# A change to a kernel

A Trainium2 kernel in Tile. Each change is traced through the code before it is run; then its result is given, and at the end why.

## The inputs

From the reference program:

~~~python
D_MODEL = 2048
BATCH = 1
SEQ = 512
DEPTH = 1
CHUNK = 64
MIX_WIDTH = D_MODEL
POOL_WIDTH = MIX_WIDTH // 2
POOL_WINDOWS = (2, 4, 8, 16)
POOL_GROUP = POOL_WIDTH // len(POOL_WINDOWS)
HGRN_WIDTH = MIX_WIDTH - POOL_WIDTH
HGRN_HEAD_DIM = 128
HGRN_HEADS = HGRN_WIDTH // HGRN_HEAD_DIM
IN_WIDTH = POOL_WIDTH + 4 * HGRN_WIDTH
D_FF = 4 * D_MODEL
EPS = 1e-6
kernel_name = "hybrid_pool_hgrn2_sandwich_block"
_drawn_inputs = setup_inputs
def setup_inputs(seed: int = 0) -> dict:
    key = jax.random.key(seed)
    ks = jax.random.split(key, 16)
    f32 = jnp.float32
    nrm = lambda k, s, sc: jax.random.normal(k, s, f32) * sc
    gain = lambda k, s: 1.0 + 0.05 * jax.random.normal(k, s, f32)
    return {
        "x": jax.random.normal(ks[0], (BATCH, SEQ, D_MODEL), f32),
        "w_in": nrm(ks[1], (DEPTH, D_MODEL, IN_WIDTH), D_MODEL ** -0.5),
        "pool_w": nrm(ks[2], (DEPTH, len(POOL_WINDOWS), POOL_GROUP, POOL_GROUP), POOL_GROUP ** -0.5),
        "pool_b": nrm(ks[3], (DEPTH, len(POOL_WINDOWS), POOL_GROUP), 0.02),
        "pool_scale": gain(ks[4], (DEPTH, POOL_WIDTH)),
        "lb_logits": nrm(ks[5], (DEPTH + 1, HGRN_WIDTH), 0.5),
        "hgrn_norm_w": gain(ks[6], (DEPTH, HGRN_WIDTH)),
        "w_out": nrm(ks[7], (DEPTH, MIX_WIDTH, D_MODEL), MIX_WIDTH ** -0.5),
        "norm_mix_pre": gain(ks[8], (DEPTH, D_MODEL)),
        "norm_mix_post": gain(ks[9], (DEPTH, D_MODEL)),
        "norm_mlp_pre": gain(ks[10], (DEPTH, D_MODEL)),
        "norm_mlp_post": gain(ks[11], (DEPTH, D_MODEL)),
        "w_mlp_in": nrm(ks[12], (DEPTH, D_MODEL, D_FF), D_MODEL ** -0.5),
        "w_mlp_out": nrm(ks[13], (DEPTH, D_FF, D_MODEL), D_FF ** -0.5),
    }
def setup_inputs(seed=0):
    import zlib
    import numpy as np
    out = dict(_drawn_inputs(seed))
    spreads = {}
    factors = {'pool_b': 5.34}
    for name, (base, spread) in spreads.items():
        noise = np.random.default_rng([zlib.crc32(name.encode()), seed]).standard_normal(out[name].shape)
        drawn = base * np.exp(spread * noise) if base else spread * noise
        out[name] = __import__('jax').numpy.asarray(drawn.astype(out[name].dtype))
    for name, factor in factors.items():
        out[name] = (out[name] * factor).astype(out[name].dtype)
    return out
~~~

## The kernel

This version passes the check below. Parts that the changes do not touch are left out, as marked.

~~~python
from contextlib import ExitStack
import concourse.bass as bass
import concourse.tile as tile
from concourse import mybir
from concourse.masks import make_identity
from concourse._compat import with_exitstack
F32 = mybir.dt.float32
F32R = mybir.dt.float32r
U32 = mybir.dt.uint32
AF = mybir.ActivationFunctionType
ALU = mybir.AluOpType
AX = mybir.AxisListType
PSUM = bass.MemoryType.PSUM
P = 128
T = 512
NT = T // P
D = 2048
DFF = 8192
# ... lines 19 to 23 left out
def hybrid_block(
    ctx: ExitStack,
# ... lines 26 to 37 left out
    norm_mlp_post: bass.AP,
    w_mlp_in: bass.AP,
    w_mlp_out: bass.AP,
    out: bass.AP,
):
    nc = tc.nc
    ctx.enter_context(tc.manual_schedule())
    x2d = x[0]
    out2d = out[0]
    w_in2 = w_in[0]
    w_out2 = w_out[0]
    w1 = w_mlp_in[0]
    w2 = w_mlp_out[0]
    const = ctx.enter_context(tc.tile_pool(name="const", bufs=1))
    small = ctx.enter_context(tc.tile_pool(name="small", bufs=2))
    pairs = ctx.enter_context(tc.tile_pool(name="pairs", bufs=6))
# ... lines 54 to 62 stand in the diff
    nc.gpsimd.memset(ones, 1.0)
    ones_r = const.tile([P, P], F32R, name="ones_r")
    nc.vector.tensor_copy(ones_r, ones)
    masks = {}
    for m in LEVELS[:-2]:
        nb = 64 // m
        mk = const.tile([P, nb, m], F32, name=f"mask{m}")
        nc.gpsimd.memset(mk, 1.0)
        nc.gpsimd.affine_select(out=mk, in_=mk, compare_op=ALU.is_ge, fill=0.0,
                                base=0, pattern=[[-2 * m, nb], [0, m]], channel_multiplier=1)
        nc.gpsimd.affine_select(out=mk, in_=mk, compare_op=ALU.is_ge, fill=0.0,
                                base=m - 1, pattern=[[2 * m, nb], [0, m]], channel_multiplier=-1)
        masks[m] = mk
    edge = {}
# ... lines 77 to 81 left out
    NV = 56
# ... lines 83 to 89 left out
    r0 = 0
    voff = {}
    for nm, ap in (("mpre", norm_mlp_pre), ("hnw", hgrn_norm_w),
                   ("pscale", pool_scale), ("lb0", lb_logits[0:1]), ("lb1", lb_logits[1:2])):
        n = ap.shape[1] // P
        nc.gpsimd.dma_start(vrows[r0:r0 + n, :], ap[0].rearrange("(r c) -> r c", c=P))
        voff[nm] = r0
        r0 += n
    nc.gpsimd.dma_start(vrows[r0:r0 + 8, :], pool_b[0].rearrange("g (r c) -> (g r) c", c=P))
    voff["pb"] = r0
    vec = const.tile([P, NV], F32, name="vec")
    def vcol(nm, i):
        return vec[:, voff[nm] + i:voff[nm] + i + 1]
    def vcols(nm, n):
        return vec[:, voff[nm]:voff[nm] + n]
    def rsqrt_tiny(dst, m_ap, n):
        s = small.tile([P, n], F32, name="rs_s")
        nc.scalar.activation(out=s, in_=m_ap, func=AF.Sqrt)
        nc.vector.reciprocal(out=dst, in_=s)
        t = small.tile([P, n], F32, name="rs_t")
        nc.vector.tensor_tensor(out=t, in0=dst, in1=dst, op=ALU.mult)
        nc.vector.tensor_tensor(out=t, in0=t, in1=m_ap, op=ALU.mult)
        nc.vector.tensor_scalar(out=t, in0=t, scalar1=-0.5, scalar2=1.5, op0=ALU.mult, op1=ALU.add)
        nc.vector.tensor_tensor(out=dst, in0=dst, in1=t, op=ALU.mult)
    def mean_eps(dst, ss, n):
        nc.vector.tensor_scalar(out=dst, in0=ss, scalar1=1.0 / n, scalar2=EPS, op0=ALU.mult, op1=ALU.add)
    def row_bcast(dst, col):
        dg = small.tile([P, NT, P], F32, tag="junk", name="rb_dg")
        nc.vector.tensor_tensor(out=dg, in0=ident.unsqueeze(1).to_broadcast([P, NT, P]),
                                in1=col.unsqueeze(2).to_broadcast([P, NT, P]), op=ALU.mult)
        yield 2
        ps = pss.tile([P, T], F32, tag="s", name="rb_ps")
        nc.tensor.matmul(ps, ones, dg.rearrange("p a b -> p (a b)"), start=True, stop=True)
        nc.scalar.copy(out=dst, in_=ps)
    class Clock:
        def __init__(self):
            self.tasks = []
        def add(self, gen, wait=0):
            self.tasks.append([wait, gen])
        def tick(self):
            for tk in list(self.tasks):
                if tk[0] > 0:
                    tk[0] -= 1
                if tk[0] == 0:
                    try:
                        tk[0] = next(tk[1])
                    except StopIteration:
                        self.tasks.remove(tk)
        def drain(self):
            while self.tasks:
                self.tick()
    clock = Clock()
# ... lines 142 to 148 stand in the diff
            return g
        next(g, None)
# ... lines 151 to 156 stand in the diff
        raw = wraw.tile([P, 4, 512], F32, tag="raw", name=f"wr{i}")
        src = ap[r:r + 512, c:c + 512].rearrange("(kt p) c -> p kt c", p=P)
        wtiles[i] = raw
        n = 4 // pieces
        for k in range(0, 4, n):
            nc.sync.dma_start(raw[:, k:k + n, :], src[:, k:k + n, :])
            yield
# ... lines 164 to 175 stand in the diff
            ks = slice(k, k + n)
            nc.scalar.copy(out=hi[:, ks, :], in_=raw[:, ks, :])
            nc.vector.tensor_tensor(out=lo[:, ks, :], in0=raw[:, ks, :], in1=hi[:, ks, :].bitcast(F32),
                                    op=ALU.subtract)
            if k + n < 4:
                yield
    def w_split(pieces=2):
# ... lines 183 to 191 stand in the diff
        i = unit_no[0]
        unit_no[0] += 1
        while wnext["split"] <= i:
            w_split()
            w_dma()
        return wtiles.pop(i)
    def block(bank, act, w, j, w_stationary, first, last, kts=range(4)):
        (ah, al), (wh, wl) = act, w
        js = slice(j * P, (j + 1) * P)
        for kt in kts:
            if w_stationary:
                ops = ((wh[:, kt, js], ah[:, kt, :]), (wh[:, kt, js], al[:, kt, :]),
                       (wl[:, kt, js], ah[:, kt, :]))
            else:
                ops = ((ah[:, kt, js], wh[:, kt, :]), (ah[:, kt, js], wl[:, kt, :]),
                       (al[:, kt, js], wh[:, kt, :]))
            for oi, (l, r) in enumerate(ops):
# ... lines 209 to 216 stand in the diff
            act = acts[ui]
            if banks is None:
                banks = new_banks(name)
            if feeder and ui == 0:
                sp = w_split_gen(4)
                feeder(0, 0)
                next(sp, None)
                w = take_unit()
                for kt in range(4):
                    if kt < 3:
                        feeder(0, kt + 1)
                        next(sp, None)
                    if kt == 2:
                        next(sp, None)
                        w_dma()
                        sp = w_split_gen(2)
                        next(sp, None)
                    for j in range(4):
                        block(banks[j], act, w, j, w_stationary, True, n == 1, kts=(kt,))
                    clock.tick()
                    if kt == 2:
                        next(sp, None)
                        w_dma()
                    if kt:
                        feeder(1, kt - 1)
                feeder(1, 3)
                continue
            w = take_unit()
            sp = w_split_gen(2)
            for j in range(4):
                block(banks[j], act, w, j, w_stationary, ui == 0, ui == n - 1)
                if ui == n - 1:
                    evac(j, banks[j])
                if feeder and ui < n - 1:
                    feeder(ui + 1, j)
                if j < 2:
                    next(sp, None)
                    if j == 1:
                        w_dma()
                clock.tick()
        if merge:
            ws = []
            for _ in range(merge):
                if wnext["split"] <= unit_no[0]:
                    w_split(4)
                    w_dma()
                ws.append(take_unit())
            if banks is None:
                banks = new_banks(name)
            for j in range(4):
                for k in range(merge):
                    ui = n - merge + k
                    block(banks[j], acts[ui], ws[k], j, w_stationary, ui == 0, ui == n - 1)
# ... lines 270 to 275 stand in the diff
        for u in range(4):
            wlist.append((w_in2, u * 512, c * 512))
    mix_rows = (1024, 0, 1536, 512)
    for n in range(4):
# ... lines 280 to 296 stand in the diff
    rbc = const.tile([P, T], F32, name="rbc")
    hg = tc.tile_pool(name="hg", bufs=1)
    hgp = hg.__enter__()
    xts = []
    for u in range(4):
        xt = hgp.tile([P, NT, 512], F32, tag=("Q", "K", "V", "ST")[u], name=f"xt{u}")
        src = x2d[:, u * 512:(u + 1) * 512].rearrange("(t p) c -> p t c", p=P)
        xts.append(xt)
        if u == 0:
            first_w = w_dma(4)
            for k in range(4):
                nc.sync.dma_start(xt[:, :, k * P:(k + 1) * P], src[:, :, k * P:(k + 1) * P])
                next(first_w, None)
        else:
            nc.sync.dma_start(xt, src)
        if u == 1:
            w_dma()
    def keep_warm(n):
        ps = pss.tile([P, P], F32, tag="s", name="warm_ps")
        for _ in range(n):
            nc.tensor.matmul(ps, ident, ones, start=True, stop=True)
    keep_warm(6)
    npre = const.tile([P, 16], F32, name="npre")
    pps = pss.tile([P, 512], F32, tag="s", name="pps")
    nc.tensor.transpose(out=pps[:, :16], in_=prow, identity=ident[:16, :16])
    nc.vector.tensor_copy(npre, pps[:, :16])
    def vec_task():
        vps = pss.tile([P, 512], F32, tag="s", name="vps")
        nc.tensor.transpose(out=vps[:, :NV], in_=vrows, identity=ident[:NV, :NV])
        nc.vector.tensor_copy(vec, vps[:, :NV])
        yield 1
    def feed(pair, kt, srcs, gain):
        ph, pl = pair
        ps = pss.tile([P, 512], F32, tag="s", name="fps")
        for t in range(NT):
            nc.tensor.transpose(out=ps[:, t * P:(t + 1) * P], in_=srcs[t], identity=ident)
        nc.scalar.activation(out=ph[:, kt, :], in_=ps, func=AF.Copy, scale=gain)
        nc.vector.scalar_tensor_tensor(out=pl[:, kt, :], in0=ps, scalar=gain, in1=ph[:, kt, :].bitcast(F32),
                                       op0=ALU.mult, op1=ALU.subtract)
    def feed_x(u, kt):
        feed(xT[u], kt, [xts[u][:, t, kt * P:(kt + 1) * P] for t in range(NT)], npre[:, u * 4 + kt:u * 4 + kt + 1])
    def norm1_task():
        for u in range(4):
            for t in range(NT):
                junk = small.tile([P, 512], F32, tag="junk", name="junk")
                nc.scalar.activation(out=junk, in_=xts[u][:, t, :], func=AF.Square,
                                     accum_out=ss_x[:, t, u:u + 1])
# ... lines 344 to 368 left out
    def pool_chunk(c, tags):
        st = {}
        UW = PAD + T
        def evac(j, bank):
            if j == 0:
                st["U"] = hgp.tile([P, 4, UW], F32, tag=tags[0], name=f"pu{c}")
                nc.gpsimd.memset(st["U"][:, :, 0:PAD], 0.0)
                st["pw"] = hgp.tile([P, 2, 2, 256], F32, tag="ST", name=f"pw{c}")
                nc.sync.dma_start(st["pw"], pool_w[0, 2 * c:2 * c + 2].rearrange("g (ct p) o -> p g ct o", p=P))
            nc.vector.tensor_tensor(out=st["U"][:, j, PAD:], in0=bank, in1=rbc, op=ALU.mult)
        def task():
            U = st["U"]
            A = hgp.tile([P, 4, UW], F32, tag=tags[1], name=f"pa{c}")
            B = hgp.tile([P, 4, UW], F32, tag=tags[2], name=f"pb{c}")
            def add(dst, src, sh, lo, sl):
                nc.vector.tensor_tensor(out=dst[:, sl, lo:], in0=src[:, sl, lo:], in1=src[:, sl, lo - sh:UW - sh],
                                        op=ALU.add)
# ... lines 386 to 396 left out
            def split(g, sl, s):
# ... lines 398 to 440 left out
    class Hgrn:
# ... lines 442 to 479 left out
                pr = small.tile([P, 512], F32, tag="junk", name="pr")
# ... lines 481 to 533 left out
        def merge(self, m, hp, ps):
            nb = 64 // m
            dst = self.ST[:, 2 * hp:2 * hp + 2].rearrange("p h w (b two i) -> p (h w) b two i", two=2, i=m)
            src = ps.rearrange("p (x b i) -> p x b i", b=nb, i=m)
# ... lines 538 to 541 left out
            else:
                mk = masks[m].bitcast(U32).unsqueeze(1).to_broadcast([P, 8, nb, m])
                nc.vector.copy_predicated(dst[:, :, :, 1, :], mk, src)
        def states(self):
            self.S = []
            kts = {}
            for h in range(5):
                if h < 4:
                    tp = pss.tile([P, NT, P], F32, tag="s", name="ktps")
# ... lines 551 to 554 left out
                if h:
# ... lines 556 to 560 left out
                    S = hgp.tile([P, 3, P], F32, tag=f"S{g}", name=f"S{self.c}_{g}")
# ... lines 562 to 568 left out
        def outputs(self):
            c = self.c
            ssh = small.tile([P, 4, NT], F32, name="ssh")
            for h in range(4):
                hs = slice(h * P, (h + 1) * P)
# ... lines 574 to 580 left out
                sq = small.tile([P, 512], F32, tag="junk", name="junk")
# ... lines 582 to 589 left out
            ph, pl = new_pair(f"mh{c}")
# ... lines 591 to 596 left out
            for h in range(4):
                ps = pss.tile([P, 512], F32, tag="s", name="ops")
                for w in range(NT):
                    nc.tensor.transpose(out=ps[:, w * P:(w + 1) * P], in_=self.G[:, w, h * P:(h + 1) * P],
                                        identity=ident)
                g = vcol("hnw", 4 * c + h)
                nc.scalar.activation(out=ph[:, h, :], in_=ps, func=AF.Copy, scale=g)
                nc.vector.scalar_tensor_tensor(out=pl[:, h, :], in0=ps, scalar=g, in1=ph[:, h, :].bitcast(F32),
                                               op0=ALU.mult, op1=ALU.subtract)
                yield 1
# ... lines 607 to 615 left out
    def chain(*gens):
        for g in gens:
            yield from g()
    clock.add(norm1_task(), 3)
    clock.add(vec_task(), 9)
    clock.add(lower_bound_task(), 14)
    for ci, c in enumerate(proj_order):
        gemm_group(f"pj{c}", xT, c not in (V0, V1, G0, G1), evacs[c],
                   feeder=feed_x if ci == 0 else None)
        if c == U0:
            clock.add(pt0(), 1)
        elif c == U1:
            clock.add(pt1(), 1)
        elif c in (F0, F1):
            clock.add(hgr[c == F1].gates(), 1)
        elif c in (G0, G1):
            clock.add(hgr[c == G1].outputs(), 1)
    class MixActs:
        order = (("h", 0), ("p", 0), ("h", 1), ("p", 1))
        def __len__(self):
            return 4
        def __getitem__(self, i):
            return mixp[self.order[i]]
    ss_m = const.tile([P, NT, 4], F32, name="ss_m")
# ... lines 640 to 649 stand in the diff
    def row_rstd(t):
        ss = small.tile([P, 1], F32, name="sst")
        m = small.tile([P, 1], F32, name="msq")
        y = small.tile([P, 1], F32, name="rt_y")
        r = small.tile([P, 1], F32, name="rt")
        nc.vector.tensor_reduce(out=ss, in_=ss_m[:, t, :], axis=AX.X, op=ALU.add)
        nc.scalar.activation(out=y, in_=ss, func=AF.Sqrt, scale=1.0 / D, bias=eps_t)
        mean_eps(m, ss, D)
        nc.vector.reciprocal(out=y, in_=y)
# ... lines 659 to 704 stand in the diff
                late_pools()
            yv = late["Y"][t][:, n * 512:(n + 1) * 512]
            junk = small.tile([P, 512], F32, tag="junk", name="junk")
            nc.scalar.activation(out=junk, in_=bank, func=AF.Square, accum_out=ss_m[:, t, n:n + 1])
            nc.vector.tensor_tensor(out=yv, in0=bank, in1=late["wpost"][:, n * 512:(n + 1) * 512], op=ALU.mult)
# ... lines 710 to 789 stand in the diff
    import numpy as np
    import concourse.bacc as bacc
    from concourse.bass_utils import run_bass_kernel_spmd
    nc = bacc.Bacc("TRN2", target_bir_lowering=False, num_devices=1)
    arrays, args = {}, []
    for name in _INS:
        a = np.ascontiguousarray(inputs[name])
        arrays[f"in_{name}"] = a
        args.append(nc.dram_tensor(f"in_{name}", a.shape, mybir.dt.from_np(a.dtype), kind="ExternalInput").ap())
    args.append(nc.dram_tensor("out_0", (1, T, D), F32, kind="ExternalOutput").ap())
    with tile.TileContext(nc) as tc:
        hybrid_block(tc, *args)
    r = run_bass_kernel_spmd(nc, [arrays], core_ids=[0])
    return r.results[0]["out_0"]
~~~

## The check

Each version is built for the chip and then run in the instruction-level simulator with its race detector on. The run must end, and the outputs must be finite and agree with the reference within bounds. A version can fail by a data race, a semaphore race, a deadlock, NaN or inf, wrong values, a read of memory that it has not written, or a refusal by the build. The simulator fills memory that was never written with NaN and refuses most reads of bytes that still belong to an earlier tile. Tile gives a tile its slot at its first write; tiles of one tag take their slots in the order in which the code first writes them, while other ready work may be reordered; a deadlock over slots is found when the kernel is built.

## Change 1, to the kernel above

~~~diff
--- before.py
+++ after.py
@@ -54,9 +54,11 @@
     wraw = ctx.enter_context(tc.tile_pool(name="wraw", bufs=2))
     wspl = ctx.enter_context(tc.tile_pool(name="wspl", bufs=2))
     dram = ctx.enter_context(tc.tile_pool(name="dram", bufs=1, space=bass.MemoryType.DRAM))
-    psg = ctx.enter_context(tc.tile_pool(name="psg", bufs=4, space=PSUM))
-    pss = ctx.enter_context(tc.tile_pool(name="pss", bufs=4, space=PSUM))
+    psg = ctx.enter_context(tc.tile_pool(name="psg", bufs=2, space=PSUM))
+    pss_pool = tc.tile_pool(name="pss", bufs=4, space=PSUM)
+    pss = pss_pool.__enter__()
     x2_dram = dram.tile([T, D], F32, name="x2_dram")
+    h1_dram = dram.tile([DFF // 512, 2, P, 4, 256], F32, name="h1_dram")
     ident = const.tile([P, P], F32, name="ident")
     make_identity(nc, ident)
     ones = const.tile([P, P], F32, name="ones")
@@ -142,7 +144,7 @@
     wlist = []
     wtiles = {}
     wnext = {"dma": 0, "split": 0}
-    w_home = {}
+    behind = {"dma": [], "split": []}
     def w_dma(pieces=1):
         g = w_dma_gen(pieces)
         if pieces > 1:
@@ -151,6 +153,8 @@
     def w_dma_gen(pieces):
         i = wnext["dma"]
         if i >= len(wlist):
+            if behind["dma"]:
+                behind["dma"].pop(0)()
             return
         wnext["dma"] += 1
         ap, r, c = wlist[i]
@@ -164,12 +168,13 @@
     def w_split_gen(pieces):
         i = wnext["split"]
         if i >= len(wlist):
+            if behind["split"]:
+                yield from behind["split"].pop(0)()
             return
         wnext["split"] += 1
         raw = wtiles[i]
-        pool, th, tl = w_home.get(i, (wspl, "hi", "lo"))
-        hi = pool.tile([P, 4, 512], F32R, tag=th, name=f"wh{i}")
-        lo = pool.tile([P, 4, 512], F32R, tag=tl, name=f"wl{i}")
+        hi = wspl.tile([P, 4, 512], F32R, tag="hi", name=f"wh{i}")
+        lo = wspl.tile([P, 4, 512], F32R, tag="lo", name=f"wl{i}")
         wtiles[i] = (hi, lo)
         n = 4 // pieces
         for k in range(0, 4, n):
@@ -183,9 +188,8 @@
         for _ in w_split_gen(pieces):
             pass
     def new_pair(nm):
-        h = pairs.tile([P, 4, 512], F32R, tag="ph", name=nm + "h")
-        l = pairs.tile([P, 4, 512], F32R, tag="pl", name=nm + "l")
-        return h, l
+        t = pairs.tile([P, 2, 4, 512], F32R, tag="pp", name=nm)
+        return t[:, 0], t[:, 1]
     unit_no = [0]
     late = {}
     def take_unit():
@@ -209,8 +213,9 @@
                 nc.tensor.matmul(bank, l, r, start=first and kt == 0 and oi == 0,
                                  stop=last and kt == 3 and oi == 2)
     def new_banks(name):
-        return [psg.tile([P, 512], F32, tag="g", name=f"{name}_{j}") for j in range(4)]
-    def gemm_group(name, acts, w_stationary, evac, feeder=None, merge=0):
+        g = [psg.tile([P, 2, 512], F32, tag="g", name=f"{name}_{j}") for j in range(2)]
+        return [g[j // 2][:, j % 2] for j in range(4)]
+    def gemm_group(name, acts, w_stationary, evac, feeder=None, merge=0, during=None):
         banks = None
         n = len(acts)
         for ui in range(n - merge):
@@ -270,6 +275,8 @@
                     if ui == n - 1:
                         evac(j, banks[j])
                     clock.tick()
+                    if during:
+                        during(j, k)
     U0, U1, Q0, Q1, F0, F1, V0, V1, G0, G1 = range(10)
     proj_order = (U0, F0, Q0, V0, G0, F1, Q1, V1, G1, U1)
     for c in proj_order:
@@ -280,17 +287,6 @@
         for r in mix_rows:
             wlist.append((w_out2, r, n * 512))
     NC = DFF // 512
-    def add_in(c):
-        for u in range(4):
-            wlist.append((w1, u * 512, c * 512))
-    add_in(0)
-    for c in range(NC):
-        if c + 1 < NC:
-            add_in(c + 1)
-        for n in range(4):
-            if c == NC - 1:
-                w_home[len(wlist)] = (pairs, "ph", "pl")
-            wlist.append((w2, c * 512, n * 512))
     xT = [new_pair(f"xT{u}") for u in range(4)]
     ss_x = const.tile([P, NT, 4], F32, name="ss_x")
     rstd1 = const.tile([P, NT], F32, name="rstd1")
@@ -640,10 +636,11 @@
     def late_pools():
         clock.drain()
         hg.__exit__(None, None, None)
-        yp = ctx.enter_context(tc.tile_pool(name="yp", bufs=1))
-        tp2 = ctx.enter_context(tc.tile_pool(name="tp2", bufs=2))
-        late["tp2"] = tp2
-        late["Y"] = [yp.tile([P, D], F32, name=f"Y{t}") for t in range(NT)]
+        yp = ctx.enter_context(tc.tile_pool(name="yp", bufs=2))
+        tp2 = ctx.enter_context(tc.tile_pool(name="tp2", bufs=3))
+        late["tp2"], late["yp"] = tp2, yp
+        ys = [yp.tile([P, 2, D], F32, tag="Y", name=f"Y{k}") for k in range(2)]
+        late["Y"] = [ys[t // 2][:, t % 2, :] for t in range(NT)]
         late["wpost"] = tp2.tile([P, D], F32, tag="big", bufs=1, name="wpost")
         nc.gpsimd.dma_start(late["wpost"], norm_mix_post[0:1, :].broadcast_to([P, D]))
         nc.scalar.mul(late["wpost"], late["wpost"], -0.5)
@@ -659,46 +656,43 @@
         nc.vector.scalar_tensor_tensor(out=r, in0=y, scalar=m, in1=y, op0=ALU.mult, op1=ALU.mult)
         nc.vector.scalar_tensor_tensor(out=r, in0=r, scalar=3.0, in1=y, op0=ALU.subtract, op1=ALU.mult)
         return r
-    h2 = []
     ss2 = const.tile([P, NT, 4], F32, name="ss2")
     rstd2 = const.tile([P, NT], F32, name="rstd2")
     def residual_task(t):
         Y = late["Y"]
-        if t == 0:
-            h2.extend(new_pair(f"h2{u}") for u in range(4))
         rt = row_rstd(t)
         for u in range(4):
             us = slice(u * 512, (u + 1) * 512)
             yv = Y[t][:, us]
             nc.vector.scalar_tensor_tensor(out=yv, in0=yv, scalar=rt, in1=late["xr", t][:, us],
                                            op0=ALU.mult, op1=ALU.add)
-            if t == 3:
-                yield 1
+            if t >= 2 and u == 1:
+                yield 2
         nc.gpsimd.dma_start(x2_dram[t * P:(t + 1) * P, :], Y[t])
-        if t < 3:
+        if t < 2:
             yield 3
             row_square(t)
-    def feed_h(u, kt):
-        Y = late["Y"]
-        c = u * 512 + kt * P
-        feed(h2[u], kt, [Y[t][:, c:c + P] for t in range(NT)], vcol("mpre", u * 4 + kt))
     def row_square(t):
         for u in range(4):
             junk = small.tile([P, 512], F32, tag="junk", name="junk")
             nc.scalar.activation(out=junk, in_=late["Y"][t][:, u * 512:(u + 1) * 512], func=AF.Square,
                                  accum_out=ss2[:, t, u:u + 1])
     def norm2_task():
-        row_square(3)
-        yield 1
+        for t in (2, 3):
+            row_square(t)
+            yield 1
         ssr = small.tile([P, NT], F32, name="ssr")
         nc.vector.tensor_reduce(out=ssr, in_=ss2, axis=AX.X, op=ALU.add)
         mean_eps(ssr, ssr, D)
         rsqrt_tiny(rstd2, ssr, NT)
         yield from row_bcast(rbc, rstd2)
-    def load_xr(t):
-        xr = pairs.tile([P, D], F32, tag="ph" if t < 2 else "pl", name=f"xr{t}")
-        nc.gpsimd.dma_start(xr, x2d[t * P:(t + 1) * P, :])
-        late["xr", t] = xr
+        late["rbc2"] = True
+    def load_xr(i):
+        xr = pairs.tile([P, 2, D], F32, tag="pp", name=f"xr{i}")
+        for k in range(2):
+            t = 2 * i + k
+            nc.gpsimd.dma_start(xr[:, k], x2d[t * P:(t + 1) * P, :])
+            late["xr", t] = xr[:, k]
     def evac_mix(n):
         def f(t, bank):
             if n == 0 and t == 0:
@@ -710,80 +704,407 @@
             if n == 3:
                 clock.add(residual_task(t), 0)
         return f
+    NP = DFF // 1024
+    ORDER = (1, 2, 5, 3, 6, 7, 4)
+    slots = [(g, i, q) for g in range(2 * NP) for i in ORDER for q in range(2)]
+    X, YZ, HI, LO, A = {}, {}, {}, {}, {}
+    def w_block(g, a, b, q):
+        if g < NP:
+            w, r0, c0 = w1, (2 * (a - 1) + q) * 512, (2 * g + b - 1) * 512
+        else:
+            w, r0, c0 = w2, (2 * (g - NP) + a - 1) * 512, (2 * q + b - 1) * 512
+        return w[r0:r0 + 512, c0:c0 + 512].rearrange("(kt p) c -> p kt c", p=P)
+    def load_x(x):
+        if x < 4 * NP:
+            nc.sync.dma_start(X[x % 3], w_block(x // 2, 1, 1, x % 2))
+    def load_yz(n):
+        if n < 8 * NP:
+            g, k = divmod(n, 4)
+            nc.sync.dma_start(YZ[n % 2], w_block(g, 2, 1 + k // 2, k % 2))
+    def split_gen(k):
+        if k >= len(slots):
+            return
+        g, i, q = slots[k]
+        x, n = 2 * g + q, 4 * g + q + (0 if i == 2 else 2)
+        raw, hi, lo = X[x % 3] if i in (1, 5, 6, 4) else YZ[n % 2], HI[k % 2], LO[k % 2]
+        for h in range(2):
+            ks = slice(2 * h, 2 * h + 2)
+            nc.scalar.copy(out=hi[:, ks, :], in_=raw[:, ks, :])
+            nc.vector.tensor_tensor(out=lo[:, ks, :], in0=raw[:, ks, :], in1=hi[:, ks, :].bitcast(F32),
+                                    op=ALU.subtract)
+            if h == 0:
+                yield
+        more = {1: (1, 2), 5: (2, 2), 6: (2, 1), 3: (1, 2)}.get(i)
+        if more:
+            nc.gpsimd.dma_start(raw, w_block(g, *more, q), accum_op=ALU.add)
+        elif i == 4:
+            load_x(x + 3)
+        else:
+            load_yz(n + 2)
+    def w_split_all(k):
+        for _ in split_gen(k):
+            pass
+    def begin_x(x):
+        X[x] = wraw.tile([P, 4, 512], F32, tag="raw", name=f"X{x}")
+        load_x(x)
+    def new_act(i, pool=None, tag="pp"):
+        A[i] = (pool or pairs).tile([P, 2, 8, 256], F32R, tag=tag, name=f"a{i}")
+    def split_in(i, q, src, neg=False):
+        a = A[i][:, :, 4 * q:4 * q + 4]
+        if neg:
+            nc.scalar.activation(out=a[:, 0], in_=src, func=AF.Copy, scale=-1.0)
+            nc.vector.scalar_tensor_tensor(out=a[:, 1], in0=src, scalar=-1.0, in1=a[:, 0].bitcast(F32),
+                                           op0=ALU.mult, op1=ALU.subtract)
+        else:
+            nc.scalar.copy(out=a[:, 0], in_=src)
+            nc.vector.tensor_tensor(out=a[:, 1], in0=src, in1=a[:, 0].bitcast(F32), op=ALU.subtract)
+    def to_sum(dst, src, op):
+        nc.vector.tensor_tensor(out=dst, in0=dst, in1=src, op=op)
+    RM = {}
+    def raw_in(tp, kh, q):
+        if (tp, kh) == (2, 2):
+            if q not in RM:
+                RM[q] = tp2.tile([P, 4, 256], F32, tag="tmp", bufs=3, name=f"A22{q}")
+            return RM[q]
+        return RM[tp, kh][:, 4 * q:4 * q + 4]
+    def feed_in(tp, u, engine):
+        dst = raw_in(tp, 1 + u // 2, u % 2)
+        for k2 in range(2):
+            ps = pss.tile([P, 2, 256], F32, tag="s", name="fps")
+            for k in range(2):
+                c = u * 512 + (2 * k2 + k) * P
+                for t in range(2):
+                    nc.tensor.transpose(out=ps[:, k, t * P:(t + 1) * P],
+                                        in_=late["Y"][2 * tp - 2 + t][:, c:c + P], identity=ident)
+            g0 = u * 4 + 2 * k2
+            if engine == "act":
+                for k in range(2):
+                    nc.scalar.activation(out=dst[:, 2 * k2 + k], in_=ps[:, k], func=AF.Copy,
+                                         scale=vcol("mpre", g0 + k))
+            else:
+                gain = vec[:, voff["mpre"] + g0:voff["mpre"] + g0 + 2].unsqueeze(2).to_broadcast([P, 2, 256])
+                nc.vector.tensor_tensor(out=dst[:, 2 * k2:2 * k2 + 2], in0=ps, in1=gain, op=ALU.mult)
+    def during_mix(j, k):
+        if (j, k) == (2, 1):
+            for x in range(2):
+                if x not in X:
+                    begin_x(x)
+            yx = pairs.tile([P, 2, 2048], F32, tag="pp", name="YX")
+            X[2], YZ[1] = (yx[:, h].rearrange("p (a b) -> p a b", a=4) for h in range(2))
+            ru = pairs.tile([P, 2, 8, 256], F32, tag="pp", name="RU")
+            RM[1, 1] = yx[:, 0].rearrange("p (a b) -> p a b", a=8)
+            RM[2, 1], RM[1, 2] = ru[:, 0], ru[:, 1]
+            load_yz(1)
+            new_act(1)
+            feed_in(1, 0, "act")
+            split_in(1, 0, raw_in(1, 1, 0))
+        elif (j, k) == (3, 0):
+            HI[0] = wspl.tile([P, 4, 512], F32R, tag="hi", name="mh0")
+            LO[0] = wspl.tile([P, 4, 512], F32R, tag="lo", name="ml0")
+            w_split_all(0)
+    behind["dma"] = [lambda: begin_x(0), lambda: begin_x(1)]
     for n in range(4):
         if n == 2:
-            for t in range(NT):
-                load_xr(t)
-        gemm_group(f"om{n}", MixActs(), False, evac_mix(n), merge=2 if n == 3 else 0)
-    clock.add(norm2_task(), 4)
-    keep_warm(12)
-    h1 = {}
-    def evac_in(c):
-        def f(j, bank):
-            if j == 0:
-                h1[c] = new_pair(f"h1_{c}")
-            ph, pl = h1[c]
-            r = late["tp2"].tile([P, 512], F32, tag="tmp", bufs=2, name="r")
-            nc.vector.scalar_tensor_tensor(out=r, in0=bank, scalar=0.0, in1=rbc, op0=ALU.max, op1=ALU.mult)
-            nc.scalar.activation(out=r, in_=r, func=AF.Square)
-            nc.scalar.copy(out=ph[:, j, :], in_=r)
-            nc.vector.tensor_tensor(out=pl[:, j, :], in0=r, in1=ph[:, j, :].bitcast(F32), op=ALU.subtract)
-        return f
-    def evac_out(c, n):
-        def f(t, bank):
-            yv = late["Y"][t][:, n * 512:(n + 1) * 512]
-            if c == 0:
-                nc.scalar.copy(out=yv, in_=bank)
+            load_xr(0)
+            load_xr(1)
+        last = n == 3
+        gemm_group(f"om{n}", MixActs(), False, evac_mix(n), merge=2 if last else 0,
+                   during=during_mix if last else None)
+    tp2, yp = late["tp2"], late["yp"]
+    YZ[0] = tp2.tile([P, 4, 512], F32, tag="big", bufs=1, name="YZ0")
+    load_yz(0)
+    HI[1] = wspl.tile([P, 4, 512], F32R, tag="hi", name="mh1")
+    LO[1] = wspl.tile([P, 4, 512], F32R, tag="lo", name="ml1")
+    ps_in = [psg.tile([P, 2, 512], F32, tag="g", name=f"mi{k}") for k in range(2)]
+    PA, PG = ps_in[0:1], ps_in[1:2]
+    def spl(i, q, tp, kh, neg=False):
+        return lambda: split_in(i, q, raw_in(tp, kh, q), neg)
+    def acc(dst, src, op, q):
+        return lambda: to_sum(raw_in(*dst, q), raw_in(*src, q), op)
+    def s7(q):
+        return acc((1, 1), (2, 1), ALU.subtract, q)
+    def s1(q):
+        return acc((2, 1), (2, 2), ALU.subtract, q)
+    def s2(q):
+        return acc((2, 2), (1, 1), ALU.add, q)
+    def s3(q):
+        return acc((1, 2), (2, 2), ALU.subtract, q)
+    def feed_step(tp, u, engine):
+        return lambda: feed_in(tp, u, engine)
+    plan = {
+        0: ([feed_step(1, 1, "act"), spl(1, 1, 1, 1)], [feed_step(1, 2, "dve")]),
+        1: ([lambda: new_act(2), spl(2, 0, 1, 2)], [feed_step(1, 3, "act")]),
+        2: ([spl(2, 1, 1, 2), feed_step(2, 0, "dve")], [feed_step(2, 2, "act"), s7(0)]),
+        3: ([lambda: new_act(5), s1(0), spl(5, 0, 2, 1), feed_step(2, 1, "dve")], [feed_step(2, 3, "act"), s7(1), lambda: clock.add(norm2_task(), 0)]),
+        4: ([s1(1), spl(5, 1, 2, 1), lambda: new_act(4), spl(4, 0, 2, 2)], [s2(0), s3(0)]),
+        5: ([lambda: new_act(6, yp, "Y"), spl(6, 0, 2, 2, True), lambda: new_act(3, yp, "Y"), spl(3, 0, 1, 2)],
+            [spl(4, 1, 2, 2), s2(1), s3(1)]),
+        6: ([spl(3, 1, 1, 2)], [spl(6, 1, 2, 2, True)]),
+        8: ([lambda: new_act(7), spl(7, 0, 1, 1)], []),
+        9: ([spl(7, 1, 1, 1)], []),
+        10: ([lambda: load_x(2)], []),
+    }
+    def products_in(k, hook):
+        g, i, q = slots[k]
+        main = PA if i in (1, 6, 7, 4) else PG
+        a, hi, lo = A[i], HI[k % 2], LO[k % 2]
+        first = i in (1, 2, 5) and q == 0
+        mk = [(m, kt) for m in range(4) for kt in range(4)]
+        if k == 0:
+            mk.sort(key=lambda x: x[1])
+        for n, (m, kt) in enumerate(mk):
+            r = a[:, :, 4 * q + kt]
+            ms = slice(m * P, (m + 1) * P)
+            st, sp = first and kt == 0, q == 1 and kt == 3
+            if g:
+                o = main[m // 2][:, m % 2].rearrange("p (a b) -> p a b", a=2)
+                nc.tensor.matmul(o, hi[:, kt, ms], r, start=st, stop=False, skip_group_check=True)
+                nc.tensor.matmul(o[:, 0], lo[:, kt, ms], r[:, 0], start=False, stop=sp, skip_group_check=True)
             else:
-                nc.vector.tensor_tensor(out=yv, in0=yv, in1=bank, op=ALU.add)
-        return f
-    gemm_group("mi0", h2, True, evac_in(0), feeder=feed_h)
-    for c in range(NC - 1):
-        gemm_group(f"mi{c + 1}", h2, True, evac_in(c + 1))
-        for n in range(4):
-            gemm_group(f"mo{c}_{n}", [h1[c]], False, evac_out(c, n))
-    c = NC - 1
-    tp2, Y = late["tp2"], late["Y"]
-    wpost2 = tp2.tile([P, D], F32, tag="big", bufs=1, name="wpost2")
-    nc.gpsimd.dma_start(wpost2, norm_mlp_post[0:1, :].broadcast_to([P, D]))
-    nc.scalar.mul(wpost2, wpost2, -0.5)
-    ws = [take_unit() for _ in range(4)]
-    xr = []
-    for t in range(3):
-        if t < 2:
-            xr.append(pairs.tile([P, D], F32, tag=("ph", "pl")[t], name=f"xs{t}"))
-        else:
-            xr.append(tp2.tile([P, D], F32, tag="xr", bufs=1, name=f"xs{t}"))
-        nc.sync.dma_start(xr[t], x2_dram[t * P:(t + 1) * P, :])
-    for t in range(NT):
-        if t == 3:
-            xr.append(pairs.tile([P, D], F32, tag="ph", name="xs3"))
-            nc.sync.dma_start(xr[3], x2_dram[3 * P:4 * P, :])
-            yw = pairs.tile([P, D], F32, tag="pl", name="yw")
-        banks = new_banks(f"mo{c}_{t}")
-        for n in range(4):
-            block(banks[n], h1[c], ws[n], t, False, True, True)
-            us = slice(n * 512, (n + 1) * 512)
-            if t:
-                if n == 0:
-                    rt = row_rstd(t - 1)
-                yv = Y[t - 1][:, us]
-                nc.vector.scalar_tensor_tensor(out=yv, in0=yv, scalar=rt, in1=wpost2[:, us],
-                                               op0=ALU.mult, op1=ALU.mult)
-                nc.gpsimd.tensor_tensor(out=yv, in0=yv, in1=xr[t - 1][:, us], op=ALU.add)
-                nc.sync.dma_start(out2d[(t - 1) * P:t * P, us], yv)
-            yv = Y[t][:, us]
-            nc.vector.tensor_tensor(out=yv, in0=yv, in1=banks[n], op=ALU.add)
-            junk = small.tile([P, 512], F32, tag="junk", name="junk")
-            nc.scalar.activation(out=junk, in_=yv, func=AF.Square, accum_out=ss_m[:, t, n:n + 1])
-            if t == 3:
-                nc.vector.tensor_tensor(out=yw[:, us], in0=yv, in1=wpost2[:, us], op=ALU.mult)
-    rt = row_rstd(3)
-    for n in range(4):
-        us = slice(n * 512, (n + 1) * 512)
-        nc.vector.scalar_tensor_tensor(out=Y[3][:, us], in0=yw[:, us], scalar=rt, in1=xr[3][:, us],
-                                       op0=ALU.mult, op1=ALU.add)
-        nc.sync.dma_start(out2d[3 * P:4 * P, us], Y[3][:, us])
+                o = main[0][:, m // 2, (m % 2) * 256:(m % 2) * 256 + 256]
+                for oi, (l, x) in enumerate(((hi, 0), (hi, 1), (lo, 0))):
+                    nc.tensor.matmul(o, l[:, kt, ms], r[:, x], start=st and oi == 0 and m % 2 == 0,
+                                     stop=sp and oi == 2, skip_group_check=True)
+            if n % 4 == 3:
+                hook(n // 4)
+    tmp = {}
+    def new_tmp(i):
+        tmp[i] = tp2.tile([P, 4, 256], F32, tag="tmp", bufs=3, name=f"t{i}")
+    def finish_in(i, tp, c):
+        t = tmp[i]
+        rb = rbc[:, (tp - 1) * 256:tp * 256].unsqueeze(1).to_broadcast([P, 4, 256])
+        nc.vector.scalar_tensor_tensor(out=t, in0=t, scalar=0.0, in1=rb, op0=ALU.max, op1=ALU.mult)
+        nc.scalar.activation(out=t, in_=t, func=AF.Square)
+        nc.gpsimd.dma_start(h1_dram[c, tp - 1], t)
+    def evac_in(k, h):
+        g, i, q = slots[k]
+        if q == 0:
+            return
+        def half(banks, s_):
+            if s_ is None:
+                return banks[0][:, h].rearrange("p (a b) -> p a b", a=2)
+            return banks[h][:, :, s_ * 256:(s_ + 1) * 256]
+        def add(j, banks, sign=ALU.add, parts=(0, 1)):
+            t = tmp[j][:, 2 * h:2 * h + 2]
+            for s_ in (parts if g else (None,)):
+                nc.vector.tensor_tensor(out=t, in0=t, in1=half(banks, s_), op=sign)
+        def take(j, banks):
+            nc.scalar.copy(out=tmp[j][:, 2 * h:2 * h + 2], in_=half(banks, 0 if g else None))
+            if g:
+                add(j, banks, parts=(1,))
+        if h == 0 and i in (1, 5, 6, 4):
+            new_tmp(i)
+        if i == 1:
+            take(1, PA)
+        elif i == 2:
+            add(1, PG)
+        elif i == 5:
+            take(5, PG)
+        elif i == 6:
+            take(6, PA)
+            t = tmp[6][:, 2 * h:2 * h + 2]
+            nc.vector.tensor_tensor(out=t, in0=half(PG, 0 if g else None), in1=t, op=ALU.subtract)
+            if g:
+                add(6, PG, parts=(1,))
+        elif i == 7:
+            add(5, PA, ALU.subtract)
+        elif i == 4:
+            take(4, PA)
+        if h == 1:
+            if i == 2:
+                ends.append(lambda: finish_in(1, 1, 2 * g))
+            elif i == 6:
+                ends.append(lambda: finish_in(6, 1, 2 * g + 1))
+            elif i == 7:
+                ends.append(lambda: finish_in(5, 2, 2 * g + 1))
+            elif i == 4:
+                ends.append(lambda: finish_in(4, 2, 2 * g))
+    ends = []
+    M = {}
+    n_in = 14 * NP
+    last_in = n_in - 14
+    def begin_out(d):
+        if d == 1:
+            M["r"] = pairs.tile([P, 2, 2, 4, 256], F32, tag="pp", name="r")
+            load_r(0)
+        elif d == 3:
+            M["12"] = pairs.tile([P, 2, 2, 4, 256], F32R, tag="pp", name="o12")
+            AO[1], AO[2] = M["12"][:, 0], M["12"][:, 1]
+        elif d == 5:
+            M["y1"] = yp.tile([P, 2, D], F32, tag="Y", name="YT1")
+        elif d == 7:
+            t = pairs.tile([P, 2, 2, 4, 256], F32R, tag="pp", name="o53")
+            AO[5], AO[3] = t[:, 0], t[:, 1]
+        elif d == 9:
+            t = pairs.tile([P, 2, 2, 4, 256], F32R, tag="pp", name="o67")
+            AO[6], AO[7] = t[:, 0], t[:, 1]
+        elif d == 11:
+            M["y2"] = pairs.tile([P, 2, D], F32, tag="pp", name="YT2")
+        elif d == 13:
+            t = pairs.tile([P, 2, 2, 4, 256], F32R, tag="pp", name="o4")
+            AO[4] = t[:, 0]
+    AO = {}
+    def load_r(p):
+        if p < NP:
+            for h in range(2):
+                nc.sync.dma_start(M["r"][:, h].rearrange("p a j t -> p a (j t)"),
+                                  h1_dram[2 * p + h].rearrange("a p j t -> p a (j t)"))
+    def r_block(tp, kh):
+        return M["r"][:, kh - 1, tp - 1]
+    def split_a(i, src):
+        a = AO[i]
+        nc.scalar.copy(out=a[:, 0], in_=src)
+        nc.vector.tensor_tensor(out=a[:, 1], in0=src, in1=a[:, 0].bitcast(F32), op=ALU.subtract)
+    SO = {}
+    def sum_a(dst, a, b, op):
+        if dst not in SO:
+            SO[dst] = tp2.tile([P, 4, 256], F32, tag="tmp", bufs=3, name=f"S{dst}")
+        nc.vector.tensor_tensor(out=SO[dst], in0=a if a is not None else SO[1 - dst],
+                                in1=b if b is not None else SO[1 - dst], op=op)
+    def act_steps(p):
+        return [
+            (1, 2, lambda: split_a(1, r_block(1, 1))),
+            (2, 4, lambda: split_a(2, r_block(1, 2))),
+            (0, 0, lambda: sum_a(0, r_block(2, 1), r_block(2, 2), ALU.subtract)),
+            (5, 6, lambda: split_a(5, SO[0])),
+            (0, 0, lambda: sum_a(1, None, r_block(1, 1), ALU.subtract)),
+            (0, 0, lambda: sum_a(0, r_block(1, 2), None, ALU.add)),
+            (3, 8, lambda: split_a(3, SO[0])),
+            (6, 10, lambda: split_a(6, SO[1])),
+            (0, 0, lambda: sum_a(1, r_block(1, 1), r_block(2, 1), ALU.subtract)),
+            (7, 12, lambda: split_a(7, SO[1])),
+            (4, 14, lambda: (split_a(4, r_block(2, 2)), load_r(p + 1))),
+        ]
+    pend = []
+    for p in range(NP):
+        for n, (i, free, f) in enumerate(act_steps(p)):
+            pend.append((p, i, f, n_in + 14 * p + max(free - 14, -8 + n)))
+    ready = set()
+    def run_pend(k, most=2):
+        for _ in range(most):
+            if pend and pend[0][3] <= k:
+                p, i, f, _at = pend.pop(0)
+                f()
+                if i:
+                    ready.add((p, i))
+    for k in range(n_in):
+        g = slots[k][0]
+        before, amid = plan.get(k, ([], []))
+        def hook(n):
+            if n == 0:
+                while ends and "rbc2" in late:
+                    ends.pop(0)()
+            if n == 1:
+                for f in amid:
+                    f()
+                evac_in(k, 0)
+        w_split_all(k + 1)
+        for f in before:
+            f()
+        products_in(k, hook)
+        evac_in(k, 1)
+        run_pend(k, 1)
+        clock.tick()
+        if k >= last_in:
+            begin_out(k - last_in)
+        if k == 13:
+            assert "rbc2" in late
+            pss_pool.__exit__(None, None, None)
+            psm = ctx.enter_context(tc.tile_pool(name="psm", bufs=1, space=PSUM, reuse_waits="tile"))
+            ps_mo = [psm.tile([P, 2, 512], F32, name=f"mo{q}") for q in range(2)]
+            PA, PG = ps_in[::-1], ps_mo
+    while ends:
+        ends.pop(0)()
+    al, ga = ps_mo, ps_in[::-1]
+    def products(k):
+        g, i, q = slots[k]
+        bank = (al if i in (1, 6, 7, 4) else ga)[q]
+        a, hi, lo = AO[i], HI[k % 2], LO[k % 2]
+        hk = [(h, kt) for kt in range(4) for h in range(2)]
+        if k == len(slots) - 1:
+            hk.sort()
+        for h, kt in hk:
+            ts = slice(h * P, (h + 1) * P)
+            for oi, (l, r) in enumerate(((0, hi), (0, lo), (1, hi))):
+                nc.tensor.matmul(bank[:, h, :], a[:, l, kt, ts], r[:, kt, :],
+                                 start=i in (1, 2, 5) and kt == 0 and oi == 0,
+                                 stop=kt == 3 and oi == 2, skip_group_check=True)
+    TARGET = {1: (1, 1, 1), 2: (1, 1, 1), 5: (2, 2, 1), 3: (1, 2, 1), 6: (1, 2, -1), 7: (2, 2, -1), 4: (2, 1, 1)}
+    FIRST, LAST = (1, 5, 3, 4), (2, 6, 7, 4)
+    def y_rows(t):
+        return M["y1" if t < 2 else "y2"][:, t % 2]
+    def evac_out(k):
+        g, i, q = slots[k]
+        bank = (al if i in (1, 6, 7, 4) else ga)[q]
+        tp, b, sign = TARGET[i]
+        n = 2 * q + b - 1
+        cs = slice(n * 512, (n + 1) * 512)
+        yv = M["y1" if tp == 1 else "y2"][:, :, cs]
+        if g == NP and i in FIRST:
+            nc.scalar.copy(out=yv, in_=bank)
+            return
+        final = g == 2 * NP - 1 and i in LAST
+        end = k == len(slots) - 1
+        parts = [slice(h, h + 1) for h in range(2)] if end else [slice(0, 2)]
+        for hs in parts:
+            nc.vector.tensor_tensor(out=yv[:, hs], in0=yv[:, hs], in1=bank[:, hs],
+                                    op=ALU.add if sign > 0 else ALU.subtract)
+            if not final:
+                continue
+            for h in range(hs.start, hs.stop):
+                t = 2 * tp - 2 + h
+                junk = small.tile([P, 512], F32, tag="junk", name="junk")
+                nc.scalar.activation(out=junk, in_=yv[:, h], func=AF.Square, accum_out=ss_m[:, t, n:n + 1])
+            if end:
+                yw = M["yw"][:, hs]
+            else:
+                yw = yv
+            wp = M["wpost"][:, cs].unsqueeze(1).to_broadcast([P, hs.stop - hs.start, 512])
+            nc.vector.tensor_tensor(out=yw if end else yw[:, hs], in0=yv[:, hs], in1=wp, op=ALU.mult)
+            if end:
+                for f in finish_steps(2 + hs.start):
+                    f()
+    def finish_steps(t):
+        rt = []
+        y = y_rows(t)
+        def part(c0, c1):
+            src = M["yw"][:, t % 2] if t >= 2 and c0 == 1024 else y[:, c0:c1]
+            nc.vector.scalar_tensor_tensor(out=y[:, c0:c1], in0=src, scalar=rt[0], in1=M["xs", t][:, c0:c1],
+                                           op0=ALU.mult, op1=ALU.add)
+            nc.sync.dma_start(out2d[t * P:(t + 1) * P, c0:c1], y[:, c0:c1])
+        return [lambda: (rt.append(row_rstd(t)), part(0, 1024)), lambda: part(1024, 1536), lambda: part(1536, 2048)]
+    def load_xs(t, tl):
+        M["xs", t] = tl
+        nc.sync.dma_start(tl, x2_dram[t * P:(t + 1) * P, :])
+    def flat(tl):
+        return tl.rearrange("p a b c -> p (a b c)")
+    base = len(slots) - 14
+    steps = []
+    for k in range(n_in, len(slots)):
+        g, i, q = slots[k]
+        assert (g - NP, i) in ready
+        products(k)
+        w_split_all(k + 1)
+        run_pend(k)
+        d = k - base
+        if d == -1:
+            M["wpost"] = X[2].rearrange("p a b -> p (a b)")
+            nc.sync.dma_start(M["wpost"], norm_mlp_post[0:1, :].broadcast_to([P, D]))
+        elif d == 0:
+            nc.scalar.mul(M["wpost"], M["wpost"], -0.5)
+        elif d == 4:
+            assert not pend
+            xa, xb = M["r"], M["12"].bitcast(F32)
+            for t in range(4):
+                load_xs(t, flat((xa if t < 2 else xb)[:, t % 2]))
+            M["yw"] = tp2.tile([P, 2, 512], F32, tag="tmp", bufs=3, name="yw")
+        evac_out(k)
+        if d == 9:
+            for t in range(2):
+                steps.extend(finish_steps(t))
+        for _ in range(2):
+            if steps and d < 13:
+                steps.pop(0)()
 _INS = ['x', 'w_in', 'pool_w', 'pool_b', 'pool_scale', 'lb_logits', 'hgrn_norm_w', 'w_out',
         'norm_mix_pre', 'norm_mix_post', 'norm_mlp_pre', 'norm_mlp_post', 'w_mlp_in', 'w_mlp_out']
 def kernel(**inputs):
~~~

### Trace

1. The hunks in order.
- Pools: `psg` goes to 2 bufs of two-bank tiles, and `pss` is closed by hand. `h1_dram` is added.
- `w_dma_gen`/`w_split_gen`: past the end of `wlist` they call `behind`. `w_home` goes.
- `new_pair`: one 16 KiB tile of tag `pp` replaces the tags `ph` and `pl`.
- `new_banks`: two tiles of two banks. `gemm_group` gains `during`.
- `wlist` loses the MLP units. `late_pools` makes `yp` two tiles of tag `Y` and `tp2` tag `tmp` with 3 bufs.
- Residual and norm2 tasks get new waits. `load_xr` fills two `pp` tiles.
- The MLP becomes a seven-product scheme over 224 slots, with new holders `X`, `YZ`, `HI`, `LO`, `A`, `AO`, `M`.

2. PSUM banks. `psg` holds 2 tiles × 2 banks = 4 and `pss` 4 banks, 8 in all. At k = 13 `pss_pool.__exit__` frees 4 banks, and `psm` takes `mo0` and `mo1`, 4 banks. The assert on `"rbc2"` needs norm2 finished. It is added in the hook of k = 3, and its pieces run at the ticks of k = 3, 4, 5 and 7. The assert holds.

3. Algebra of the weights. `more` gives X the values B11, B11+B12, B11+B12+B22, then all four, for i = 1, 5, 6, 4. YZ holds B21 (i=2), B22 (i=3), B22+B12 (i=7). Activations: A1=A11, A2=A12, A5=A21−A22, A4=A22, A7=A11−A21, A6=A21−A22−A11, A3=A12−A22−A11+A21. `s7`, `s1`, `s2`, `s3` and the negated `split_in` give exactly these.

4. Are the combinations right? PA sums P1, P6, P7, P4; PG holds P2, then restarts at i=5 and sums P5+P3. `take(6, PA)` followed by PG − t gives P5+P3−P1−P6 = A11B12+A12B22. P5−P1−P6−P7 = A21B12+A22B22. P1+P6+P7+P4 = A21B11+A22B21. `act_steps` and `TARGET` give the same for the second matrix. The values close.

5. Written bits at g = 0. Two m share a bank, and `start` comes only with `m % 2 == 0`. The Trainium skill's PSUM page says a first matmul clears the whole bank's bits, and a later matmul without the flag overwrites where the bit is clear. For k = 0 the sort puts m = 0 before m = 1 at kt = 0; for other k, m = 0 is first anyway. Closed.

6. Weight rotation. X[x%3]: x=0 and x=1 are in `wraw`, and X[2] is `YX[:,0]`. `load_x(2)` at k = 10 follows the last read of raw (1,1), `spl(7,1,1,1)` at k = 9. Slot 14 (x=2) is split at k = 13. `load_x(3)` follows the split of slot 12, and x = 3 is read by slot 15. YZ[q] moves by `load_yz(n + 2)`. `YX` is therefore live to the end: at d = −1 `M["wpost"] = X[2]...` still uses it.

7. Tag `tmp`, 3 bufs. First writes: t1 (k=1), A220 (k=2), A221 (k=3), t5 (k=5). Does t5 wait for t1, whose `finish_in` stands at k = 8? A220's last read is `spl(6,0,2,2,True)` before the products of k = 5, so a slot is free. t6 (k=9) finds A221 gone after k = 6. At the turn: t5 from 103 to 110, SO0 from 106, t6 from 107 to 108, SO1 from 108, t4 from 111. Never more than 3. Closed.

8. Tag `Y`, 2 bufs. `new_act(6, yp, "Y")` and `new_act(3, yp, "Y")` are written at k = 5. Y1's last read is `row_square(3)` at the tick of k = 4; Y0's last is `feed_in(1, 3)` at k = 1. Both slots are free. Thereafter `yp` holds A6 and A3.

9. Tag `pp` at the start of the MLP, `bufs=6`. In the last mix group h0 and p0 are done, so `YX` and A1 take those slots. `RU`, first written at k=0, takes xr0, whose last reader `residual_task(1)` ran at j = 1. A2 (k=1) and A5 (k=3) take h1 and p1. A4 (k=4) takes xr1, last read at the tick of k = 1. A7 (k=8) takes RU, last read by `spl(3, 1, 1, 2)` at k = 6. Held now: YX, A1, A2, A5, A4, A7, exactly six.

10. Tag `pp` at the turn, from `last_in = 98`. Last in-phase reads: A1 at k = 99, A2 at 101, A5 at 103, A3 at 105 (a `yp` slot), A6 at 107 (a `yp` slot), A7 at 109, A4 at 111. So `pairs` gets back five slots, while YX stays.
 `begin_out` asks `pairs` for r (d=1), o12 (d=3), o53 (d=7), o67 (d=9), YT2 (d=11) and o4 (d=13). That is six tiles, with only `YT1` from `yp`. Five slots against six new tiles: is one of them released in time, or written late enough?

11. First writes by hand, with `n_in = 112`. r: `load_r(0)` at 99, A1's slot. o12: step n=0 at 112−8 = 104, A2's slot. o53: `split_a(5)`, n=3, at 107, A5's slot. o67: `split_a(6)`, n=7, max(−4, −1) gives 111, A7's slot. o4: `split_a(4)`, n=10, max(0, 2) gives 114, A4's slot. All six are held: YX, r, o12, o53, o67, o4.
 YT2: `evac_out(116)`, i = 5, q = 0, tp = 2, g = NP, does `nc.scalar.copy(out=yv, in_=bank)` into `M["y2"]`. This is the seventh tile of the tag.

12. Can any of the six be released before that copy? `AO` views are made once and rewritten for every p, so o53 is read by products up to slot 217, o67 to 221, o4 to 223. r is reloaded each p and then holds xs. o12 holds xs for tokens 256 to 511. YX feeds X[2] and YZ[1].
 The product of slot 130 (i = 5, q = 0, g = 9) restarts `ga[0]`, which the copy of slot 116 must have read. So the copy waits for a release behind products that wait for the copy. The spare slot is in `yp` (A3 and A6 gone, one taken by YT1), and a `pairs` tile cannot use it. Deferring slots to first write does not help, since the seventh first write precedes every last use.

13. Remaining places. In SBUF, `pairs` stays 6 × 16 = 96 KiB, `yp` 2 × 16 = 32 KiB, `tp2` 8 + 12 = 20 KiB against 8 + 4 + 8 before: no growth. The accumulating loads are issued from GpSimd, where the DMA page puts accumulation. They read and write `raw` after the split's reads, which Tile orders through that tile. `h1_dram` is written by `finish_in` before `load_r` in the code. `(g - NP, i) in ready` holds for g = 8: A7 enters at 113, before slot 122, and A4 at 114, before 124.

14. Weighing. Values, PSUM and `tmp` close. The one finding is certain on every schedule: seven simultaneously live `pp` tiles against `bufs=6`, first met at the write of YT2 in slot 116. A shortage of slots whose release lies behind the waiting write is a cycle, found when the kernel is built. The forecast is a deadlock.

Verdict before the run: it deadlocks (chance of passing: 7 in 100).

### Result

The version deadlocked.

~~~text
DeadlockException: Deadlock detected!
Tile YT2_9501 (needed by I-9748, InstTensorCopy from kernel.py::1044) is waiting for a slot of tag 'pp' of pool 'pairs' (bufs=6); all of that tag's slots are held by YX_4603, o12_9166, o4_9588, o53_9328, o67_9416, r_9085.
If the tiles on a line above must be live at the same time, raise bufs= for their tag or give some of them another tag.
  line 1121, in kernel: with tile.TileContext(nc) as tc:
~~~

## Trying a fix

Steps 10 to 12 found this: YT2 needs a seventh slot of `pp`, bufs=6, while the message's YX, o12, o4, o53, o67 and r hold all six. The repair gives YT2 the equally large `Y` slot that step 12 leaves spare in `yp`.

~~~diff
--- before.py
+++ after.py
@@ -940,5 +940,5 @@
             AO[6], AO[7] = t[:, 0], t[:, 1]
         elif d == 11:
-            M["y2"] = pairs.tile([P, 2, D], F32, tag="pp", name="YT2")
+            M["y2"] = yp.tile([P, 2, D], F32, tag="Y", name="YT2")
         elif d == 13:
             t = pairs.tile([P, 2, 2, 4, 256], F32R, tag="pp", name="o4")
~~~

Tag `pp` then peaks at exactly six tiles. Tag `Y` sees A6, A3, YT1 and YT2: A3 is last read at k = 105 and A6 at k = 107, before YT1 is written in slot 112 and YT2 in slot 116, so two slots suffice. Both tags hold 16 KiB tiles, so no pool grows. The risk left is a fault in the second product phase that the failed build kept from running; the traced values and slot counts make a pass likely. Chance of passing: 90 in 100.

The patched version passed the check.

The run confirms that the build ends and that the patched version passes the check; it was not run on a chip. The patch cures the fault: one tile moves to the slot of `yp` that stood idle, no order is added and no part of the change is given up. The check shows no other place that needs mending. The forecast's list for `Y` leaves out `Y0` and `Y1`, which hold its two slots before A6 and A3; the count of two stands.

## Why change 1 failed

The check's stated rule and the message decide: a tile takes its slot at its first write, and the tiles of a tag that hold a slot cannot exceed its `bufs`. Before the change the output sums stood in `yp`, as four tiles with slots of their own, and `pairs` held operand pairs, loaded rows and, at the end, `yw`, under two tags of six slots each. The change merged those tags and put half of the output sums into the merged one.

The trace in hindsight. The forecast and its cause were right, and steps 10 to 12 decided it. The message bears out that YT2 is the seventh tile of the tag, and names the six holders of step 11. The failing run settles nothing about values, written bits or the `h1_dram` order of steps 3 to 6 and 13, as no program existed. The patched version passed the simulator with those lines unchanged.

To carry over. For each tag, above all where tiles of several roles are merged under it or a phase hands its slots to the next, list every tile between its first write and last use, counting long-lived views such as `X[2]` of `YX`. Compare the peak with `bufs`, since a free slot of another tag or pool does not help. Above `bufs` a first write has to wait for a release; it is a deadlock where every release lies behind that write.
